# A change to a kernel

A Trainium2 kernel in Tile. Each change is traced through the code before it is run; then its result is given, and at the end why.

## The reference

~~~python
import jax, jax.numpy as jnp
from jax import lax
import numpy as np
D_MODEL = 2048
BATCH = 1
SEQ = 512
DEPTH = 1
D_MIX = D_MODEL
GM_WIDTH = D_MIX // 2
LRU_WIDTH = D_MIX - GM_WIDTH
CHUNK = 128
GM_HEADS = 8
GM_HEAD_DIM = GM_WIDTH // GM_HEADS
LRU_HEADS = 8
LRU_BLOCK = LRU_WIDTH // LRU_HEADS
LRU_CONV = 4
LRU_C = 8.0
FFN_MULT = 3
D_FF = FFN_MULT * D_MODEL
FFN_CONV = 3
IN_COLS = 2 * GM_WIDTH + 2 * LRU_WIDTH
RMS_EPS = 1e-6
LN_EPS = 1e-5
kernel_name = "hymba_style_gmlp_rglru_convffn"
def _rmsnorm(x, g):
    xf = x.astype(jnp.float32)
    y = xf * lax.rsqrt(jnp.mean(xf * xf, axis=-1, keepdims=True) + RMS_EPS)
    return (y * g.astype(jnp.float32)).astype(x.dtype)
def _layernorm(x, g, b):
    xf = x.astype(jnp.float32)
    mu = jnp.mean(xf, axis=-1, keepdims=True)
    xc = xf - mu
    y = xc * lax.rsqrt(jnp.mean(xc * xc, axis=-1, keepdims=True) + LN_EPS)
    return (y * g.astype(jnp.float32) + b.astype(jnp.float32)).astype(x.dtype)
def _causal_dwconv(x, w, b):
    k_width = w.shape[0]
    s = x.shape[1]
    xp = jnp.pad(x, ((0, 0), (k_width - 1, 0), (0, 0)))
    y = b
    for k in range(k_width):
        y = y + xp[:, k:k + s] * w[k]
    return y
def _spatial_gating(z, v_g, v_b, ws, bs):
    u, v = jnp.split(z, 2, axis=-1)
    v = _layernorm(v, v_g, v_b)
    bsz, s, _ = v.shape
    vc = v.reshape(bsz, s // CHUNK, CHUNK, GM_HEADS, GM_HEAD_DIM)
    mask = jnp.tril(jnp.ones((CHUNK, CHUNK), dtype=bool))
    w = jnp.where(mask[None], ws, jnp.zeros((), ws.dtype))
    mixed = jnp.einsum('hts,bcshd->bcthd', w, vc) + bs.T[None, None, :, :, None]
    return u * mixed.reshape(bsz, s, GM_WIDTH)
def _lru_combine(left, right):
    a1, b1 = left
    a2, b2 = right
    return a1 * a2, a2 * b1 + b2
def _rg_lru(x, wa, ba, wx, bx, lam):
    bsz, s, w = x.shape
    xh = x.reshape(bsz, s, LRU_HEADS, LRU_BLOCK)
    r = jax.nn.sigmoid(jnp.einsum('bshi,hij->bshj', xh, wa) + ba).reshape(bsz, s, w)
    i = jax.nn.sigmoid(jnp.einsum('bshi,hij->bshj', xh, wx) + bx).reshape(bsz, s, w)
    log_a = -LRU_C * r.astype(jnp.float32) * jax.nn.softplus(-lam.astype(jnp.float32))
    a = jnp.exp(log_a)
    mult = jnp.sqrt(-jnp.expm1(2.0 * log_a))
    b = mult * (i * x).astype(jnp.float32)
    _, h = lax.associative_scan(_lru_combine, (a, b), axis=1)
    return h.astype(x.dtype)
def setup_inputs(seed: int = 0) -> dict:
    key = jax.random.key(seed)
    ks = jax.random.split(key, 24)
    f32 = jnp.float32
    L = DEPTH
    def nrm(k, shape, scale):
        return jax.random.normal(k, shape, f32) * scale
    x = jax.random.normal(ks[0], (BATCH, SEQ, D_MODEL), f32)
    norm1_g = 1.0 + nrm(ks[1], (L, D_MODEL), 0.05)
    w_in = nrm(ks[2], (L, D_MODEL, IN_COLS), D_MODEL ** -0.5)
    gm_v_g = 1.0 + nrm(ks[3], (L, GM_WIDTH), 0.05)
    gm_v_b = nrm(ks[4], (L, GM_WIDTH), 0.02)
    gm_ws = nrm(ks[5], (L, GM_HEADS, CHUNK, CHUNK), CHUNK ** -0.5)
    gm_bs = 1.0 + nrm(ks[6], (L, GM_HEADS, CHUNK), 0.1)
    lru_conv_w = nrm(ks[7], (L, LRU_CONV, LRU_WIDTH), LRU_CONV ** -0.5)
    lru_conv_b = nrm(ks[8], (L, LRU_WIDTH), 0.02)
    lru_wa = nrm(ks[9], (L, LRU_HEADS, LRU_BLOCK, LRU_BLOCK), LRU_BLOCK ** -0.5)
    lru_ba = nrm(ks[10], (L, LRU_HEADS, LRU_BLOCK), 0.02)
    lru_wx = nrm(ks[11], (L, LRU_HEADS, LRU_BLOCK, LRU_BLOCK), LRU_BLOCK ** -0.5)
    lru_bx = nrm(ks[12], (L, LRU_HEADS, LRU_BLOCK), 0.02)
    a_c = jax.random.uniform(ks[13], (L, LRU_WIDTH), f32, 0.9, 0.999)
    a_base = a_c ** (1.0 / LRU_C)
    lru_lambda = jnp.log(a_base) - jnp.log1p(-a_base)
    gm_out_g = 1.0 + nrm(ks[14], (L, GM_WIDTH), 0.05)
    lru_out_g = 1.0 + nrm(ks[15], (L, LRU_WIDTH), 0.05)
    w_out = nrm(ks[16], (L, D_MIX, D_MODEL), D_MIX ** -0.5)
    norm2_g = 1.0 + nrm(ks[17], (L, D_MODEL), 0.05)
    ffn_w_up = nrm(ks[18], (L, D_MODEL, 2 * D_FF), D_MODEL ** -0.5)
    ffn_conv_w = nrm(ks[19], (L, FFN_CONV, 2 * D_FF), FFN_CONV ** -0.5)
    ffn_conv_b = nrm(ks[20], (L, 2 * D_FF), 0.02)
    ffn_w_down = nrm(ks[21], (L, D_FF, D_MODEL), D_FF ** -0.5)
    final_g = 1.0 + nrm(ks[22], (D_MODEL,), 0.05)
    return {
        "x": x, "norm1_g": norm1_g, "w_in": w_in,
        "gm_v_g": gm_v_g, "gm_v_b": gm_v_b, "gm_ws": gm_ws, "gm_bs": gm_bs,
        "lru_conv_w": lru_conv_w, "lru_conv_b": lru_conv_b,
        "lru_wa": lru_wa, "lru_ba": lru_ba, "lru_wx": lru_wx, "lru_bx": lru_bx,
        "lru_lambda": lru_lambda, "gm_out_g": gm_out_g, "lru_out_g": lru_out_g,
        "w_out": w_out, "norm2_g": norm2_g, "ffn_w_up": ffn_w_up,
        "ffn_conv_w": ffn_conv_w, "ffn_conv_b": ffn_conv_b, "ffn_w_down": ffn_w_down,
        "final_g": final_g,
    }
def reference(x, norm1_g, w_in, gm_v_g, gm_v_b, gm_ws, gm_bs, lru_conv_w, lru_conv_b,
              lru_wa, lru_ba, lru_wx, lru_bx, lru_lambda, gm_out_g, lru_out_g, w_out,
              norm2_g, ffn_w_up, ffn_conv_w, ffn_conv_b, ffn_w_down, final_g):
    for l in range(DEPTH):
        h = _rmsnorm(x, norm1_g[l])
        p = jnp.einsum('bsd,de->bse', h, w_in[l])
        z_gm = p[..., :2 * GM_WIDTH]
        g_lru = p[..., 2 * GM_WIDTH:2 * GM_WIDTH + LRU_WIDTH]
        x_lru = p[..., 2 * GM_WIDTH + LRU_WIDTH:]
        y_gm = _spatial_gating(jax.nn.gelu(z_gm), gm_v_g[l], gm_v_b[l], gm_ws[l], gm_bs[l])
        xr = _causal_dwconv(x_lru, lru_conv_w[l], lru_conv_b[l])
        y_lru = _rg_lru(xr, lru_wa[l], lru_ba[l], lru_wx[l], lru_bx[l], lru_lambda[l])
        y_lru = y_lru * jax.nn.gelu(g_lru)
        y = jnp.concatenate([_rmsnorm(y_gm, gm_out_g[l]), _rmsnorm(y_lru, lru_out_g[l])], axis=-1)
        x = x + jnp.einsum('bse,ed->bsd', y, w_out[l])
        h = _rmsnorm(x, norm2_g[l])
        up = jnp.einsum('bsd,df->bsf', h, ffn_w_up[l])
        up = _causal_dwconv(up, ffn_conv_w[l], ffn_conv_b[l])
        gate, val = jnp.split(up, 2, axis=-1)
        x = x + jnp.einsum('bsf,fd->bsd', jax.nn.gelu(gate) * val, ffn_w_down[l])
    return _rmsnorm(x, final_g)
_drawn_inputs = setup_inputs
def setup_inputs(seed=0):
    import zlib
    import numpy as np
    out = dict(_drawn_inputs(seed))
    spreads = {}
    factors = {'gm_v_g': 3.986, 'gm_v_b': 23.824, 'lru_ba': 24.114, 'lru_bx': 8.0, 'ffn_conv_b': 4.751}
    for name, (base, spread) in spreads.items():
        noise = np.random.default_rng([zlib.crc32(name.encode()), seed]).standard_normal(out[name].shape)
        drawn = base * np.exp(spread * noise) if base else spread * noise
        out[name] = __import__('jax').numpy.asarray(drawn.astype(out[name].dtype))
    for name, factor in factors.items():
        out[name] = (out[name] * factor).astype(out[name].dtype)
    return out
~~~

## The kernel

This version passes the check below.

~~~python
from contextlib import ExitStack
import concourse.bass as bass
import concourse.tile as tile
from concourse import mybir
from concourse._compat import with_exitstack
from concourse.masks import make_identity
F32 = mybir.dt.float32
F32R = mybir.dt.float32r
I32 = mybir.dt.int32
AF = mybir.ActivationFunctionType
ALU = mybir.AluOpType
P = 128
S = 512
D = 2048
KT = D // P
NS = S // P
NH = 8
RMS_EPS = 1e-6
LN_EPS = 1e-5
LOG2E = 1.4426950408889634
LN2_HI = 0.693359375
LN2_LO = -2.12194440e-4
V_N1 = 0
V_CW = V_N1 + 16
V_CB = V_CW + 32
V_BA = V_CB + 8
V_BX = V_BA + 8
V_LAM = V_BX + 8
V_GG = V_LAM + 8
V_LG = V_GG + 8
V_N2 = V_LG + 8
V_FW = V_N2 + 16
V_FB = V_FW + 288
V_END = V_FB + 96
B_U, B_V, B_G, B_X = 0, 2, 4, 6
NG = 12
AHEAD = 600
@with_exitstack
def hybrid_block(ctx: ExitStack, tc: tile.TileContext, x, xT, w_in, w_out, w_up, w_dn, wab, wsT, vec, bs, vgb, fg, out):
    nc = tc.nc
    const = ctx.enter_context(tc.tile_pool(name="const", bufs=1))
    wp = ctx.enter_context(tc.tile_pool(name="wp", bufs=2))
    tp = ctx.enter_context(tc.tile_pool(name="tp", bufs=2))
    rp = ctx.enter_context(tc.tile_pool(name="rp", bufs=4))
    pp = ctx.enter_context(tc.tile_pool(name="pp", bufs=8, space=bass.MemoryType.PSUM))
    def pool(name, side):
        return tc.alloc_tile_pool(name=name, bufs=1, side=side, reuse_waits="tile")
    def bank():
        return pp.tile([P, S], F32, name="ps", tag="ps")
    def tmp(name, n=S):
        return tp.tile([P, S + 4], F32, name=name, tag="t", bufs=15)[:, 0:n]
    vc = const.tile([P, V_END], F32, name="vc")
    with tc.high_priority(offset=2000):
        nc.scalar.dma_start(vc[:, 0:V_CW], vec[:, 0:V_CW])
    zeros = tmp("zeros")
    nc.vector.memset(zeros, 0.0)
    warm = bank()
    for _ in range(3):
        nc.tensor.matmul(warm, lhsT=zeros[:, 0:P], rhs=zeros, start=True, stop=True)
    table = const.tile([P, 1], F32, name="table")
    nc.scalar.activation(table, zeros[:, 0:1], AF.Gelu_apprx_tanh)
    ident = const.tile([P, P], F32, name="ident")
    make_identity(nc, ident)
    ones = const.tile([P, 1], F32, name="ones")
    nc.gpsimd.memset(ones, 1.0)
    def col(at):
        return vc[:, at:at + 1]
    def split(h, l, src):
        nc.scalar.copy(h, src)
        nc.vector.tensor_tensor(l, src, h.bitcast(F32), ALU.subtract)
    def split_scaled(h, l, src, g):
        nc.scalar.activation(h, src, AF.Identity, scale=g)
        nc.vector.scalar_tensor_tensor(l, src, g, h.bitcast(F32), ALU.mult, ALU.subtract)
    def wchunk(src, with_row=None):
        parts = []
        with tc.high_priority(offset=AHEAD):
            raw = wp.tile([P, 4, 512], F32, name="wraw", tag="wraw", bufs=2)
            srcv = src.rearrange("p (a b) -> p a b", a=4)
            if with_row is None:
                nc.sync.dma_start(raw, srcv)
            for i in range(2):
                h = wp.tile([P, 2, 512], F32R, name="wh", tag="wh", bufs=3)
                l = wp.tile([P, 2, 512], F32R, name="wl", tag="wl", bufs=3)
                if with_row is None:
                    split(h, l, raw[:, 2 * i:2 * i + 2])
                else:
                    for kk in range(2):
                        nc.sync.dma_start(raw[:, 2 * i + kk], srcv[:, 2 * i + kk])
                        with_row(2 * i + kk)
                        split(h[:, kk], l[:, kk], raw[:, 2 * i + kk])
                parts.append((h, l))
        return parts
    def mm3(ps, a, b, start, stop):
        ah, al = a
        bh, bl = b
        nc.tensor.matmul(ps, lhsT=ah, rhs=bh, start=start, stop=False)
        nc.tensor.matmul(ps, lhsT=ah, rhs=bl, start=False, stop=False)
        nc.tensor.matmul(ps, lhsT=al, rhs=bh, start=False, stop=stop)
    def sl(pair, *idx):
        return tuple(t[idx] for t in pair)
    def cols(pair, i):
        return tuple(t[:, i * P:(i + 1) * P] for t in pair)
    def project(w, block, act, channel_major, between=None, with_row=None):
        ps = [bank() for _ in range(4)]
        for kc in range(4):
            parts = wchunk(w[block, kc], with_row and (lambda kk: with_row(kc * 4 + kk)))
            for i, wt in enumerate(parts):
                for kk in range(2):
                    k = kc * 4 + i * 2 + kk
                    for j in range(4):
                        if channel_major:
                            a, b = sl(wt, slice(None), kk, slice(j * P, (j + 1) * P)), act[k]
                        else:
                            a, b = cols(act[k], j), sl(wt, slice(None), kk, slice(None))
                        mm3(ps[j], a, b, k == 0, k == KT - 1)
            if between is not None:
                between(kc)
        return ps
    def add_square(acc, y, first):
        if first:
            nc.scalar.activation(acc, y, AF.Square)
        else:
            sq = tmp("sq")
            nc.scalar.activation(sq, y, AF.Square)
            nc.vector.tensor_tensor(acc, acc, sq, ALU.add)
    def rsqrt(dst, v):
        n = v.shape[-1]
        y = tp.tile([P, n], F32, name="rs_y", tag="rs_y")
        t = tp.tile([P, n], F32, name="rs_t", tag="rs_t")
        p = tp.tile([P, n], F32, name="rs_p", tag="rs_p")
        nc.vector.tensor_scalar(t.bitcast(I32), v.bitcast(I32), 1, None, ALU.logical_shift_right)
        nc.vector.tensor_scalar(y.bitcast(I32), t.bitcast(I32), -1.0, float(0x5F3759DF), ALU.mult, ALU.add)
        nc.vector.scalar_tensor_tensor(t, y, -0.5, y, ALU.mult, ALU.mult)
        nc.vector.tensor_tensor(t, t, v, ALU.mult)
        nc.vector.scalar_tensor_tensor(y, t, 1.5, y, ALU.add, ALU.mult)
        nc.vector.tensor_tensor(t, y, y, ALU.mult)
        nc.vector.tensor_tensor(t, t, v, ALU.mult)
        nc.vector.tensor_scalar(p, t, 0.375, -1.25, ALU.mult, ALU.add)
        nc.vector.tensor_tensor(t, t, p, ALU.mult)
        nc.vector.scalar_tensor_tensor(dst, t, 1.875, y, ALU.add, ALU.mult)
    def rms_rstd(dst, sums, width, n):
        m = sums.shape[-1]
        v = tp.tile([P, n], F32, name="rms_v", tag="rms_v")
        if m > 1:
            nc.vector.tensor_reduce(v, sums, mybir.AxisListType.X, ALU.add)
            sums = v
        else:
            sums = sums[:, :, 0]
        nc.vector.tensor_scalar(v, sums, 1.0 / width, RMS_EPS, ALU.mult, ALU.add)
        rsqrt(dst, v)
    def along_free(dst, r):
        ps = bank()
        for st in range(NS):
            b = tp.tile([P, P], F32, name="rb", tag="rb")
            nc.vector.tensor_copy(b, r[:, st:st + 1].to_broadcast([P, P]))
            nc.tensor.transpose(ps[:, st * P:(st + 1) * P], b, ident)
        nc.vector.tensor_copy(dst, ps)
    yl = pool("yl", "left")
    yraw = yl.tile([P, NH, S], F32, name="yraw")
    xp = pool("xp", "left")
    xg = []
    def load_xg(k):
        xt = tmp("xt")
        nc.sync.dma_start(xt, xT[:, k])
        pair = tuple(xp.tile([P, S], F32R, name=f"xg{n}", tag=f"xg{n}", bufs=KT) for n in "hl")
        split_scaled(*pair, xt, col(V_N1 + k))
        xg.append(pair)
    ss1 = const.tile([P, NS, 4], F32, name="ss1")
    rstd1 = const.tile([P, NS], F32, name="rstd1")
    rstd1b = const.tile([P, S], F32, name="rstdb", tag="rstdb")
    xv = x.rearrange("(st p) d -> st p d", p=P)
    rows = []
    def norm1(kc):
        if kc == 1:
            with tc.high_priority(offset=100):
                nc.sync.dma_start(vc[:, V_CW:V_END], vec[:, V_CW:V_END])
                for st in range(NS):
                    rows.append(rp.tile([P, D], F32, name="xs1", tag="r"))
                    nc.sync.dma_start(rows[st], xv[st])
        elif kc == 2:
            for st in range(NS):
                for i in range(4):
                    nc.scalar.activation(tmp("sq"), rows[st][:, i * 512:(i + 1) * 512], AF.Square, accum_out=ss1[:, st, i:i + 1])
            rms_rstd(rstd1, ss1, D, NS)
        elif kc == 3:
            along_free(rstd1b, rstd1)
    px0 = project(w_in, B_X, xg, True, norm1, load_xg)
    hb = const.tile([P, 16], F32, name="hb")
    nc.vector.tensor_scalar(hb, vc[:, V_BA:V_BA + 16], 0.5, None, ALU.mult)
    def small(name):
        return const.tile([P, NH], F32, name=name)
    lam = vc[:, V_LAM:V_LAM + 8]
    nl, nx, nr, ne, c2 = small("nl"), small("nx"), small("nr"), small("ne"), small("c2")
    nc.vector.tensor_scalar(nl, lam, -1.0, 0.0, ALU.mult, ALU.max)
    nc.vector.tensor_scalar(nx, lam, -1.0, None, ALU.mult)
    nc.vector.tensor_tensor(nx, nx, lam, ALU.min)
    nc.vector.tensor_scalar(nx, nx, -87.0, None, ALU.max)
    nc.vector.tensor_scalar(ne, nx, LOG2E, 12582912.0, ALU.mult, ALU.add)
    nc.vector.tensor_scalar(ne, ne, 12582912.0, None, ALU.subtract)
    nc.vector.scalar_tensor_tensor(nr, ne, -LN2_HI, nx, ALU.mult, ALU.add)
    nc.vector.scalar_tensor_tensor(nr, ne, -LN2_LO, nr, ALU.mult, ALU.add)
    nc.vector.tensor_scalar(c2, nr, 1.0 / 5040, None, ALU.mult)
    for f in (720, 120, 24, 6, 2, 1):
        nc.vector.scalar_tensor_tensor(c2, c2, 1.0 / f, nr, ALU.add, ALU.mult)
    nc.vector.tensor_scalar(nx.bitcast(I32), ne, 127.0, 8388608.0, ALU.add, ALU.mult)
    nc.vector.scalar_tensor_tensor(ne, c2, 1.0, nx, ALU.add, ALU.mult)
    nc.vector.tensor_scalar(nr, ne, 2.0, None, ALU.add)
    nc.vector.reciprocal(nr, nr)
    nc.vector.tensor_tensor(nr, ne, nr, ALU.mult)
    nc.vector.tensor_tensor(nx, nr, nr, ALU.mult)
    nc.vector.tensor_scalar(c2, nx, 1.0 / 15, None, ALU.mult)
    for f in (13, 11, 9, 7, 5, 3):
        nc.vector.scalar_tensor_tensor(c2, c2, 1.0 / f, nx, ALU.add, ALU.mult)
    nc.vector.scalar_tensor_tensor(c2, c2, 1.0, nr, ALU.add, ALU.mult)
    nc.vector.scalar_tensor_tensor(c2, c2, 2.0, nl, ALU.mult, ALU.add)
    nc.vector.tensor_scalar(c2, c2, 2.0, None, ALU.mult)
    def padded(ps, scale, pad):
        t = tmp("pad", S + 4)
        nc.gpsimd.memset(t[:, 0:pad], 0.0)
        nc.vector.tensor_tensor(t[:, pad:pad + S], ps, scale, ALU.mult)
        return t
    def taps(dst, t, width, at, step, bias):
        nc.scalar.activation(dst, t[:, width - 1:width - 1 + S], AF.Identity, bias=bias, scale=col(at + (width - 1) * step))
        for i in range(width - 2, -1, -1):
            nc.vector.scalar_tensor_tensor(dst, t[:, i:i + S], col(at + i * step), dst, ALU.mult, ALU.add)
    def lru_in(ps, half):
        xr4 = rp.tile([P, 4, S], F32, name="xr4", tag="r")
        rows = [padded(ps[j], rstd1b, 3) for j in range(4)]
        for j in range(4):
            e = half * 4 + j
            taps(xr4[:, j], rows[j], 4, V_CW + e, 8, col(V_CB + e))
        return xr4
    def lru_gate(xr4, t4, half, j):
        e = half * 4 + j
        gates = []
        with tc.high_priority(offset=300):
            raw = tmp("graw", 2 * P).rearrange("p (a b) -> p a b", a=2)
            nc.gpsimd.dma_start(raw, wab[e])
            ga = tuple(xp.tile([P, 2, P], F32R, name=f"ga{n}", tag=f"ga{n}", bufs=2) for n in "hl")
            split(*ga, raw)
        pair = tuple(yl.tile([P, S], F32R, name=f"xr{n}", tag=f"xr{n}", bufs=2) for n in "hl")
        split(*pair, xr4[:, j])
        for n in range(2):
            ps = bank()
            mm3(ps, sl(ga, slice(None), n, slice(None)), pair, True, True)
            t = tmp("gate")
            nc.scalar.activation(t, ps, AF.Tanh, bias=hb[:, n * 8 + e:n * 8 + e + 1], scale=0.5)
            gates.append(t)
        nc.scalar.activation(t4[:, j], gates[0], AF.Tanh, bias=c2[:, e:e + 1], scale=c2[:, e:e + 1])
        nc.vector.scalar_tensor_tensor(xr4[:, j], gates[1], 1.0, xr4[:, j], ALU.add, ALU.mult)
    sqs = const.tile([P, S], F32, name="sqs")
    def lru_scan(ix4, t4, half):
        s4 = rp.tile([P, 4, S], F32, name="s4", tag="r")
        nc.scalar.activation(s4, t4, AF.Sqrt)
        for j in range(4):
            t, s, b = t4[:, j], s4[:, j], ix4[:, j]
            nc.vector.tensor_scalar(s, s, 1e-18, None, ALU.max)
            q = tmp("q")
            nc.vector.reciprocal(q, s)
            nc.vector.tensor_tensor(q, q, t, ALU.mult)
            nc.vector.tensor_tensor(q, q, s, ALU.add)
            nc.vector.tensor_tensor(b, b, q, ALU.mult)
            nc.vector.tensor_scalar(q, t, 1.0, None, ALU.add)
            nc.vector.reciprocal(s, q)
            nc.vector.scalar_tensor_tensor(b, b, 0.5, s, ALU.mult, ALU.mult)
            nc.vector.scalar_tensor_tensor(t, t, 1.0, s, ALU.subtract, ALU.mult, reverse0=True)
            nc.vector.tensor_tensor_scan(s, t, b, 0.0, ALU.mult, ALU.add)
        return s4
    def lru_out(h4, gl, half):
        for j in range(4):
            e = half * 4 + j
            y = yraw[:, e]
            nc.vector.tensor_tensor(y, h4[:, j], gl[j], ALU.mult)
            add_square(sqs, y, e == 0)
    def gelu_gate(ps):
        gl = []
        for j in range(4):
            g = tmp("g")
            nc.vector.tensor_tensor(g, ps[j], rstd1b, ALU.mult)
            nc.scalar.activation(g, g, AF.Gelu_apprx_tanh)
            gl.append(g)
        return gl
    def gates_of(xr4, half):
        t4 = rp.tile([P, 4, S], F32, name="t4", tag="r")
        return t4, lambda kc: lru_gate(xr4, t4, half, kc)
    xr0 = lru_in(px0, 0)
    t0, step = gates_of(xr0, 0)
    px1 = project(w_in, B_X + 1, xg, True, step)
    xr1 = lru_in(px1, 1)
    h0 = lru_scan(xr0, t0, 0)
    gl0 = gelu_gate(project(w_in, B_G, xg, True))
    lru_out(h0, gl0, 0)
    t1, step = gates_of(xr1, 1)
    gl1 = gelu_gate(project(w_in, B_G + 1, xg, True, step))
    h1 = lru_scan(xr1, t1, 1)
    lru_out(h1, gl1, 1)
    def gelu_rows(b):
        ps = project(w_in, b, xg, False)
        t = rp.tile([P, NS, S], F32, name="uv", tag="r")
        for st in range(NS):
            nc.scalar.activation(t[:, st], ps[st], AF.Gelu_apprx_tanh, scale=rstd1[:, st:st + 1])
        return t
    vv = [gelu_rows(B_V + i) for i in range(2)]
    bn = const.tile([P, NS, 2, 6], F32, name="bn")
    mv = const.tile([P, NS, 2], F32, name="mv")
    rv = const.tile([P, NS], F32, name="rv")
    vvar = const.tile([P, NS], F32, name="vvar")
    for st in range(NS):
        for i in range(2):
            nc.vector.bn_stats(bn[:, st, i], vv[i][:, st])
        nc.vector.bn_aggr(mv[:, st], bn[:, st].rearrange("p a b -> p (a b)"))
    nc.vector.tensor_scalar(vvar, mv[:, :, 1], LN_EPS, None, ALU.add)
    rsqrt(rv, vvar)
    vgb_t = [[tmp("vgb") for _ in range(2)] for _ in range(2)]
    for a in range(2):
        for i in range(2):
            nc.gpsimd.dma_start(vgb_t[a][i], vgb[a:a + 1, i * 512:(i + 1) * 512].broadcast_to([P, 512]))
    for i in range(2):
        for st in range(NS):
            t = vv[i][:, st]
            nc.vector.tensor_scalar(t, t, mv[:, st, 0:1], rv[:, st:st + 1], ALU.subtract, ALU.mult)
            nc.vector.tensor_tensor(t, t, vgb_t[0][i], ALU.mult)
            nc.vector.tensor_tensor(t, t, vgb_t[1][i], ALU.add)
    uu = []
    for i in range(2):
        ps = project(w_in, B_U + i, xg, True)
        t = rp.tile([P, 4, S], F32, name="uu", tag="r")
        for j in range(4):
            nc.vector.tensor_tensor(t[:, j], ps[j], rstd1b, ALU.mult)
            nc.scalar.activation(t[:, j], t[:, j], AF.Gelu_apprx_tanh)
        uu.append(t)
    xp.release()
    yg = pool("yg", "right")
    ygm = [tuple(yg.tile([P, S], F32R, name=f"ygm{n}", tag=f"ygm{n}", bufs=NH) for n in "hl") for _ in range(NH)]
    vp = pool("vp", "right")
    sqg = vp.tile([P, S], F32, name="sqg")
    ylru = []
    for e in range(NH):
        if e < 2:
            pair = tuple(yl.tile([P, S], F32R, name=f"xr{n}", tag=f"xr{n}", bufs=2) for n in "hl")
        else:
            pair = tuple(vp.tile([P, S], F32R, name=f"ylru{n}", tag=f"ylru{n}", bufs=NH - 2) for n in "hl")
        split_scaled(*pair, yraw[:, e], col(V_LG + e))
        ylru.append(pair)
    ws = vp.tile([P, NH, P], F32, name="ws")
    nc.gpsimd.dma_start(ws, wsT.rearrange("p (h t) -> p h t", h=NH))
    nc.gpsimd.affine_select(ws, ws, pattern=[[0, NH], [1, P]], compare_op=ALU.is_ge, fill=0.0, base=0, channel_multiplier=-1)
    bsb = vp.tile([P, NH, P], F32, name="bsb")
    nc.gpsimd.dma_start(bsb.rearrange("p h t -> p (h t)"), bs.broadcast_to([P, NH * P]))
    x2 = [None] * 4
    rstd_l = const.tile([P, NS], F32, name="rstd_l")
    rstd_g = const.tile([P, NS], F32, name="rstd_g")
    def out_proj(d, half, ysrc, rstd, x_in, between=None):
        ps = [bank() for _ in range(NS)]
        for c in range(2):
            parts = wchunk(w_out[d, half * 2 + c])
            for i, wt in enumerate(parts):
                for kk in range(2):
                    e = c * 4 + i * 2 + kk
                    for st in range(NS):
                        mm3(ps[st], cols(ysrc[e], st), sl(wt, slice(None), kk, slice(None)), e == 0, e == NH - 1)
            if between is not None:
                between(c)
        for st in range(NS):
            nc.vector.scalar_tensor_tensor(x_in[:, st], ps[st], rstd[:, st:st + 1], x_in[:, st], ALU.mult, ALU.add)
    def load_x(d):
        t = rp.tile([P, NS, 512], F32, name="x2", tag="r")
        nc.gpsimd.dma_start(t, x.rearrange("(st p) d -> p st d", p=P)[:, :, d * 512:(d + 1) * 512])
        return t
    def channel_rstd(dst, sq):
        ps = bank()
        for st in range(NS):
            nc.tensor.matmul(ps[:, st:st + 1], lhsT=sq[:, st * P:(st + 1) * P], rhs=ones, start=True, stop=True)
        v = const.tile([P, NS, 1], F32, name="sq_s", tag="sq_s")
        nc.vector.tensor_copy(v[:, :, 0], ps[:, 0:NS])
        rms_rstd(dst, v, 1024, NS)
    def spatial(i):
        for j in range(4):
            h = i * 4 + j
            ps = bank()
            for c in range(NS):
                nc.tensor.matmul(ps[:, c * P:(c + 1) * P], lhsT=vv[i][:, c, j * P:(j + 1) * P], rhs=ws[:, h], start=True, stop=True)
            y = uu[i][:, j]
            m = tmp("mix")
            nc.vector.tensor_tensor(m.rearrange("p (c t) -> p c t", c=NS), ps.rearrange("p (c t) -> p c t", c=NS), bsb[:, h:h + 1].broadcast_to([P, NS, P]), ALU.add)
            nc.vector.tensor_tensor(y, y, m, ALU.mult)
            split_scaled(*ygm[h], y, col(V_GG + h))
            add_square(sqg, y, h == 0)
    def lru_norm(c):
        if c == 0:
            channel_rstd(rstd_l, sqs)
        spatial(c)
    x2[0] = load_x(0)
    out_proj(0, 1, ylru, rstd_l, x2[0], lru_norm)
    for d in range(1, 4):
        x2[d] = load_x(d)
        out_proj(d, 1, ylru, rstd_l, x2[d], lambda c: channel_rstd(rstd_g, sqg) if (d, c) == (3, 0) else None)
    vp.release()
    yl.release()
    np_ = pool("np_", "left")
    xn = []
    ss2 = const.tile([P, NS, 4], F32, name="ss2")
    def norm_in(d):
        for st in range(NS):
            sq = tmp("sq")
            nc.scalar.activation(sq, x2[d][:, st], AF.Square, accum_out=ss2[:, st, d:d + 1])
        for j in range(4):
            k = d * 4 + j
            ps = bank()
            for st in range(NS):
                nc.tensor.transpose(ps[:, st * P:(st + 1) * P], x2[d][:, st, j * P:(j + 1) * P], ident)
            pair = tuple(np_.tile([P, S], F32R, name=f"xn{n}", tag=f"xn{n}", bufs=KT) for n in "hl")
            split_scaled(*pair, ps, col(V_N2 + k))
            xn.append(pair)
    for d in range(4):
        out_proj(d, 0, ygm, rstd_g, x2[d], lambda c: norm_in(d - 1) if d and c == 0 else None)
    rstd2 = const.tile([P, NS], F32, name="rstd2")
    rstd2b = const.tile([P, S], F32, name="rstdb", tag="rstdb")
    def last_norm(kc):
        if kc == 0:
            norm_in(3)
            rms_rstd(rstd2, ss2, D, NS)
        elif kc == 2:
            along_free(rstd2b, rstd2)
    yg.release()
    ap = pool("ap", "right")
    def up_gate(g):
        ps = project(w_up, g, xn, True, last_norm if g == 0 else None)
        res = []
        for j in range(4):
            f = g * 4 + j
            t = padded(ps[j], rstd2b, 2)
            c = tmp("c")
            taps(c, t, 3, V_FW + f, 96, col(V_FB + f))
            nc.scalar.activation(c, c, AF.Gelu_apprx_tanh)
            res.append(c)
        return res
    def up_val(g, gates):
        ps = project(w_up, NG + g, xn, True)
        a = tuple(ap.tile([P, 4, S], F32R, name=f"a{n}", tag=f"a{n}", bufs=2) for n in "hl")
        for j in range(4):
            f = 48 + g * 4 + j
            t = padded(ps[j], rstd2b, 2)
            c = tmp("c")
            taps(c, t, 3, V_FW + f, 96, col(V_FB + f))
            nc.vector.tensor_tensor(c, c, gates[j], ALU.mult)
            split(a[0][:, j], a[1][:, j], c)
        return a
    def down(g, a):
        for d in range(4):
            ps = [bank() for _ in range(NS)]
            for i, wt in enumerate(wchunk(w_dn[g, d])):
                for kk in range(2):
                    f = i * 2 + kk
                    for st in range(NS):
                        mm3(ps[st], sl(a, slice(None), f, slice(st * P, (st + 1) * P)), sl(wt, slice(None), kk, slice(None)), f == 0, f == 3)
            for st in range(NS):
                nc.vector.tensor_tensor(x2[d][:, st], x2[d][:, st], ps[st], ALU.add)
    prev = None
    for g in range(NG):
        gates = up_gate(g)
        a = up_val(g, gates)
        if prev is not None and g < NG - 1:
            down(g - 1, prev)
        last, prev = prev, a
    np_.release()
    fp = pool("fp", "left")
    down(NG - 2, last)
    wd = []
    for d in range(4):
        raw = wp.tile([P, 2048], F32, name="wraw", tag="wraw", bufs=2)
        nc.sync.dma_start(raw, w_dn[NG - 1, d])
        pair = tuple(fp.tile([P, 4, 512], F32R, name=f"wd{n}", tag=f"wd{n}", bufs=4) for n in "hl")
        split(*pair, raw.rearrange("p (a b) -> p a b", a=4))
        wd.append(pair)
    fgb = []
    for d in range(4):
        t = tmp("fgb")
        nc.gpsimd.dma_start(t, fg[:, d * 512:(d + 1) * 512].broadcast_to([P, 512]))
        fgb.append(t)
    ss3 = const.tile([P, NS, 5], F32, name="ss3")
    rstd3 = const.tile([P, NS], F32, name="rstd3")
    for st in range(NS):
        last_rows = st == NS - 1
        pieces = [(d, 0, 512) for d in range(4)]
        if last_rows:
            pieces[3:] = [(3, 0, 256), (3, 256, 512)]
        for n, (d, lo, hi) in enumerate(pieces):
            ps = bank()[:, 0:hi - lo]
            for f in range(4):
                mm3(ps, sl(prev, slice(None), f, slice(st * P, (st + 1) * P)), sl(wd[d], slice(None), f, slice(lo, hi)), f == 0, f == 3)
            t = x2[d][:, st, lo:hi]
            nc.vector.tensor_tensor(t, t, ps, ALU.add)
            sq = tmp("sq")
            nc.scalar.activation(sq[:, 0:hi - lo], t, AF.Square, accum_out=ss3[:, st, n:n + 1])
            if last_rows and n < 3:
                nc.gpsimd.tensor_tensor(t, t, fgb[d][:, lo:hi], ALU.mult)
        rms_rstd(rstd3[:, st:st + 1], ss3[:, st:st + 1, 0:len(pieces)], D, 1)
        r = rstd3[:, st:st + 1]
        for n, (d, lo, hi) in enumerate(pieces):
            t = x2[d][:, st, lo:hi]
            if not last_rows or n >= 3:
                nc.vector.scalar_tensor_tensor(t, t, r, fgb[d][:, lo:hi], ALU.mult, ALU.mult)
            elif n % 2:
                nc.vector.tensor_scalar(t, t, r, None, ALU.mult)
            else:
                nc.scalar.mul(t, t, r)
            eng = nc.scalar if last_rows and n % 2 == 0 else nc.sync
            eng.dma_start(out[st * P:(st + 1) * P, d * 512 + lo:d * 512 + hi], t)
    fp.release()
    ap.release()
def kernel(**inputs):
    import numpy as np
    import concourse.bacc as bacc
    from concourse.bass_utils import run_bass_kernel_spmd
    def c(a):
        return np.ascontiguousarray(a)
    i = {k: np.asarray(v) for k, v in inputs.items()}
    x = i["x"][0]
    def rows(a):
        return a.reshape(-1, P).T
    vec = np.concatenate(
        [rows(i["norm1_g"][0])]
        + [rows(i["lru_conv_w"][0, k]) for k in range(4)]
        + [rows(i["lru_conv_b"][0]), rows(i["lru_ba"][0].reshape(-1)), rows(i["lru_bx"][0].reshape(-1)), rows(i["lru_lambda"][0])]
        + [rows(i["gm_out_g"][0]), rows(i["lru_out_g"][0]), rows(i["norm2_g"][0])]
        + [rows(i["ffn_conv_w"][0, k]) for k in range(3)]
        + [rows(i["ffn_conv_b"][0])],
        axis=1,
    )
    arrays = {
        "x": c(x),
        "xT": c(x.T.reshape(KT, P, S).transpose(1, 0, 2)),
        "w_in": c(i["w_in"][0].reshape(4, 4, P, 8, 512).transpose(3, 0, 2, 1, 4)).reshape(8, 4, P, 2048),
        "w_out": c(i["w_out"][0].reshape(4, 4, P, 4, 512).transpose(3, 0, 2, 1, 4)).reshape(4, 4, P, 2048),
        "w_up": c(i["ffn_w_up"][0].reshape(4, 4, P, 24, 512).transpose(3, 0, 2, 1, 4)).reshape(24, 4, P, 2048),
        "w_dn": c(i["ffn_w_down"][0].reshape(NG, 4, P, 4, 512).transpose(0, 3, 2, 1, 4)).reshape(NG, 4, P, 2048),
        "wab": c(np.stack([i["lru_wa"][0], i["lru_wx"][0]], axis=2)),
        "wsT": c(i["gm_ws"][0].transpose(2, 0, 1)).reshape(P, 1024),
        "vec": c(vec),
        "bs": c(i["gm_bs"][0]).reshape(1, 1024),
        "vgb": c(np.stack([i["gm_v_g"][0], i["gm_v_b"][0]])),
        "fg": c(i["final_g"]).reshape(1, D),
    }
    nc = bacc.Bacc("TRN2", target_bir_lowering=False, num_devices=1)
    args = [nc.dram_tensor(n, a.shape, mybir.dt.from_np(a.dtype), kind="ExternalInput").ap() for n, a in arrays.items()]
    args.append(nc.dram_tensor("out", (S, D), F32, kind="ExternalOutput").ap())
    with tile.TileContext(nc) as tc:
        hybrid_block(tc, *args)
    r = run_bass_kernel_spmd(nc, [arrays], core_ids=[0])
    return r.results[0]["out"].reshape(1, S, D)
~~~

## The check

Each version is built for the chip and then run in the instruction-level simulator with its race detector on. The run must end, and the outputs must be finite and agree with the reference within bounds. A version can fail by a data race, a semaphore race, a deadlock, NaN or inf, wrong values, a read of memory that it has not written, or a refusal by the build. The simulator fills memory that was never written with NaN and refuses most reads of bytes that still belong to an earlier tile. Tile gives a tile its slot at its first write; tiles of one tag take their slots in the order in which the code first writes them, while other ready work may be reordered; a deadlock over slots is found when the kernel is built.

## Change 1, to the kernel above

~~~diff
--- before.py
+++ after.py
@@ -52,6 +52,7 @@
     vc = const.tile([P, V_END], F32, name="vc")
     with tc.high_priority(offset=2000):
         nc.scalar.dma_start(vc[:, 0:V_CW], vec[:, 0:V_CW])
+    nc.scalar.dma_start(vc[:, V_CW:V_END], vec[:, V_CW:V_END])
     zeros = tmp("zeros")
     nc.vector.memset(zeros, 0.0)
     warm = bank()
@@ -148,6 +149,11 @@
             sums = sums[:, :, 0]
         nc.vector.tensor_scalar(v, sums, 1.0 / width, RMS_EPS, ALU.mult, ALU.add)
         rsqrt(dst, v)
+    def channel_rstd(dst, sq, width):
+        ps = bank()
+        for st in range(NS):
+            nc.tensor.matmul(ps[:, st:st + 1], lhsT=sq[:, st * P:(st + 1) * P], rhs=ones, start=True, stop=True)
+        rms_rstd(dst, ps[:, 0:NS].rearrange("p (a b) -> p a b", b=1), width, NS)
     def along_free(dst, r):
         ps = bank()
         for st in range(NS):
@@ -159,29 +165,19 @@
     yraw = yl.tile([P, NH, S], F32, name="yraw")
     xp = pool("xp", "left")
     xg = []
+    sqx = const.tile([P, S], F32, name="sqs")
     def load_xg(k):
         xt = tmp("xt")
         nc.sync.dma_start(xt, xT[:, k])
         pair = tuple(xp.tile([P, S], F32R, name=f"xg{n}", tag=f"xg{n}", bufs=KT) for n in "hl")
         split_scaled(*pair, xt, col(V_N1 + k))
         xg.append(pair)
-    ss1 = const.tile([P, NS, 4], F32, name="ss1")
+        add_square(sqx, xt, k == 0)
     rstd1 = const.tile([P, NS], F32, name="rstd1")
     rstd1b = const.tile([P, S], F32, name="rstdb", tag="rstdb")
-    xv = x.rearrange("(st p) d -> st p d", p=P)
-    rows = []
     def norm1(kc):
-        if kc == 1:
-            with tc.high_priority(offset=100):
-                nc.sync.dma_start(vc[:, V_CW:V_END], vec[:, V_CW:V_END])
-                for st in range(NS):
-                    rows.append(rp.tile([P, D], F32, name="xs1", tag="r"))
-                    nc.sync.dma_start(rows[st], xv[st])
-        elif kc == 2:
-            for st in range(NS):
-                for i in range(4):
-                    nc.scalar.activation(tmp("sq"), rows[st][:, i * 512:(i + 1) * 512], AF.Square, accum_out=ss1[:, st, i:i + 1])
-            rms_rstd(rstd1, ss1, D, NS)
+        if kc == 2:
+            channel_rstd(rstd1, sqx, D)
         elif kc == 3:
             along_free(rstd1b, rstd1)
     px0 = project(w_in, B_X, xg, True, norm1, load_xg)
@@ -233,7 +229,7 @@
     def lru_gate(xr4, t4, half, j):
         e = half * 4 + j
         gates = []
-        with tc.high_priority(offset=300):
+        with tc.high_priority(offset=AHEAD):
             raw = tmp("graw", 2 * P).rearrange("p (a b) -> p a b", a=2)
             nc.gpsimd.dma_start(raw, wab[e])
             ga = tuple(xp.tile([P, 2, P], F32R, name=f"ga{n}", tag=f"ga{n}", bufs=2) for n in "hl")
@@ -248,7 +244,7 @@
             gates.append(t)
         nc.scalar.activation(t4[:, j], gates[0], AF.Tanh, bias=c2[:, e:e + 1], scale=c2[:, e:e + 1])
         nc.vector.scalar_tensor_tensor(xr4[:, j], gates[1], 1.0, xr4[:, j], ALU.add, ALU.mult)
-    sqs = const.tile([P, S], F32, name="sqs")
+    sqs = sqx
     def lru_scan(ix4, t4, half):
         s4 = rp.tile([P, 4, S], F32, name="s4", tag="r")
         nc.scalar.activation(s4, t4, AF.Sqrt)
@@ -367,13 +363,6 @@
         t = rp.tile([P, NS, 512], F32, name="x2", tag="r")
         nc.gpsimd.dma_start(t, x.rearrange("(st p) d -> p st d", p=P)[:, :, d * 512:(d + 1) * 512])
         return t
-    def channel_rstd(dst, sq):
-        ps = bank()
-        for st in range(NS):
-            nc.tensor.matmul(ps[:, st:st + 1], lhsT=sq[:, st * P:(st + 1) * P], rhs=ones, start=True, stop=True)
-        v = const.tile([P, NS, 1], F32, name="sq_s", tag="sq_s")
-        nc.vector.tensor_copy(v[:, :, 0], ps[:, 0:NS])
-        rms_rstd(dst, v, 1024, NS)
     def spatial(i):
         for j in range(4):
             h = i * 4 + j
@@ -388,13 +377,13 @@
             add_square(sqg, y, h == 0)
     def lru_norm(c):
         if c == 0:
-            channel_rstd(rstd_l, sqs)
+            channel_rstd(rstd_l, sqs, 1024)
         spatial(c)
     x2[0] = load_x(0)
     out_proj(0, 1, ylru, rstd_l, x2[0], lru_norm)
     for d in range(1, 4):
         x2[d] = load_x(d)
-        out_proj(d, 1, ylru, rstd_l, x2[d], lambda c: channel_rstd(rstd_g, sqg) if (d, c) == (3, 0) else None)
+        out_proj(d, 1, ylru, rstd_l, x2[d], lambda c: channel_rstd(rstd_g, sqg, 1024) if (d, c) == (3, 0) else None)
     vp.release()
     yl.release()
     np_ = pool("np_", "left")
~~~

### Trace

1. The hunks in order.
 - Hunk 1: `nc.scalar.dma_start(vc[:, V_CW:V_END], vec[:, V_CW:V_END])` moves to the start of the kernel, on the ACT queue at ordinary priority. It fills columns 16 to 503 of `vc`.
 - Hunk 2: `channel_rstd(dst, sq, width)` is defined early. It takes one bank of tag `ps`, runs four matmuls into columns 0 to 3, and gives a PSUM view straight to `rms_rstd`.
 - Hunk 3: `sqx`, a [128, 512] tile of `const`, is added under the name `sqs`. `load_xg` gains `add_square(sqx, xt, k == 0)`. `ss1`, `xv`, `rows` and the four `xs1` tiles of tag `r` go. `norm1` now calls `channel_rstd(rstd1, sqx, D)` at `kc == 2`, with `along_free` still at `kc == 3`.
 - Hunk 4: the priority offset in `lru_gate` goes from 300 to 600.
 - Hunk 5: `sqs = sqx` replaces the separate tile.
 - Hunk 6: the old `channel_rstd` and its tile `sq_s` go.
 - Hunks 7 and 8: both later calls pass 1024.

2. The `vc` load. The first DMA covers 0:16 and the second 16:504, with V_END = 16+32+8+8+8+8+8+8+16+288+96 added to V_CW's base: V_CW=16, V_CB=48, V_BA=56, V_BX=64, V_LAM=72, V_GG=80, V_LG=88, V_N2=96, V_FW=112, V_FB=400, V_END=496. The last column is therefore 495, not 503 as step 1 says. The ranges 0:16 and 16:496 are disjoint and cover the tile. The first reader of the second range is `nc.vector.tensor_scalar(hb, vc[:, V_BA:V_BA + 16], ...)`, later in program order, so the tracked dependency makes it wait for the DMA. `load_xg` reads only `col(V_N1 + k)`, columns 0 to 15. This closes.

3. Legality of the new `channel_rstd`. `ps[:, 0:NS].rearrange("p (a b) -> p a b", b=1)` has shape [128, 4, 1]. In `rms_rstd`, `m = 1`, so `sums = sums[:, :, 0]` is [128, 4] and `tensor_scalar(v, sums, ...)` reads PSUM on VectorE and writes SBUF. It is one fp32 PSUM input, which the Trainium skill's PSUM page allows to VectorE. Columns 0 to 3 are exactly those the four matmuls write. Each matmul has `start=True`; by that page this clears bits and leaves the data of the other columns, and nothing accumulates afterwards. The operands are fp32 [128, 128] and [128, 1]. `ones` is written by GpSimd before the first call. This closes.

4. Does the formula match an RMS norm over D? `xt` holds `xT[:, k]`, which is channel k*128+p on partition p and token s along the free dimension. `add_square` is given raw `xt`, not the version scaled by `norm1_g`, so it gathers x squared. The matmul with `lhsT=sq[:, st * P:(st + 1) * P]` and `rhs=ones` sums over partitions and leaves token st*128+m on partition m, column st. That is the layout `rstd1` needs. Dividing by `width = D = 2048` is right when all 16 values of k are in `sqx`.

5. Are all 16 in it when it is read? The loop in `project` is `for kc in range(4)`, first `parts = wchunk(w[block, kc], with_row and (lambda kk: with_row(kc * 4 + kk)))`, then the matmuls, then `between(kc)`.
 - kc = 0: `wchunk` calls `load_xg` for k = 0, 1, 2, 3; k = 0 overwrites `sqx`, the others add. `norm1(0)` does nothing.
 - kc = 1: k = 4 to 7 are added. `norm1(1)` now does nothing.
 - kc = 2: k = 8 to 11 are added. Then `norm1(2)` issues `channel_rstd(rstd1, sqx, D)`. At that point 12 tiles, 1536 channels, are in the sum.
 - kc = 3: k = 12 to 15 are added, after the read in program order. `norm1(3)` only runs `along_free(rstd1b, rstd1)`.
 The removed code read full rows of x from DRAM, so its position at `kc == 2` did not depend on how many channel tiles had been loaded.

6. Could the priority block bring the last four adds ahead of the read? `with tc.high_priority(offset=AHEAD)` around `with_row` changes which ready work goes first. The add for k = 12 writes `sqx`, which the matmuls of `channel_rstd` read earlier in the traced program. That is a write after a read, one of the tracked dependencies, so the add waits. The read gets the 12-tile sum on every schedule. Nothing recomputes `rstd1` afterwards.

7. Size of the effect. x is standard normal, so the computed mean square is about 1536/2048 = 0.75 of the true one, and `rstd1` is about 1/sqrt(0.75) = 1.155 times too large, with a further spread from token to token. Could later normalisation hide it? `rstd1b` multiplies the LRU input, the gate and u before `Gelu_apprx_tanh`, and `rstd1` is the scale in `gelu_rows`. GELU is not homogeneous, and the LRU gates pass through `Tanh` with fixed biases. The later RMS norms and the layer norm remove a common factor but not the change of shape. A deviation of some percent in the mixer output enters `x2` through `out_proj` and reaches `out`. `mm3` takes each operand split in two and spends three matmuls per product, which points to errors far below that. The bound itself is not printed.

8. Slots of tag `t`, 15 buffers. Each k now takes an `xt` and, for k > 0, an `sq`. `xt` is free after the split and the Square; `sq` is free after the VectorE add. The add for k = 12 also waits for the four small matmuls, which need only earlier adds and the PE work before them. Program order is a valid order for all of these, and each holder's release precedes the request that needs its slot well inside 15 tiles. No cycle appears.

9. PSUM slots. Project holds four banks, and `channel_rstd` and `along_free` each take one, so six of eight at most, `warm` having been written earlier and left behind. The `ps` of `channel_rstd` is freed after one VectorE read. This closes.

10. `sqs = sqx`. `lru_out` with e = 0 overwrites the tile by `nc.scalar.activation(acc, y, AF.Square)`; its dependence on the adds and matmuls of the first use is tracked on the same tile. `channel_rstd(rstd_l, sqs, 1024)` then reads all eight terms. No stale part remains, and space falls slightly as `ss1` and `sq_s` go.

11. The offset of 600 in `lru_gate`. `raw` takes a slot of tag `t` in code order and `ga` keeps two buffers, whose readers are the `mm3` calls of the same j. Only the choice among ready work changes. The names `rows` and `xv` that went have no outside reader: `lru_in` makes its own `rows`, and `load_x` rearranges x itself.

12. Weighing. The single fault is the read of `sqx` at `kc == 2` with 12 of 16 channel tiles summed; it is certain on every schedule, finite and fully ordered, so neither a race nor a NaN precedes it. The build finds nothing illegal in the new operands. The forecast is wrong values, with `rstd1` about 15% too large.

Verdict before the run: it gives wrong values (chance of passing: 3 in 100).

### Result

The version gave wrong values.

~~~text
output 0 (1, 512, 2048): relative error 4.174e-02 (under 2e-2 is asked for); farthest at (0, 370, 35): 0.17707648873329163 for -0.038125813007354736
~~~

## Trying a fix

Step 5 found this fault: at `kc == 2`, `sqx` holds 12 of 16 channel tiles. The scale error of step 7 fits the relative error 4.174e-02 against the allowed 2e-2. The repair must put `channel_rstd(rstd1, sqx, D)` after the add for k = 15 and before `along_free`.

~~~diff
--- before.py
+++ after.py
@@ -177,7 +177,6 @@
     rstd1b = const.tile([P, S], F32, name="rstdb", tag="rstdb")
     def norm1(kc):
-        if kc == 2:
+        if kc == 3:
             channel_rstd(rstd1, sqx, D)
-        elif kc == 3:
             along_free(rstd1b, rstd1)
     px0 = project(w_in, B_X, xg, True, norm1, load_xg)
~~~

At `kc == 3` all 16 adds precede the four small matmuls in program order, so `rstd1` divides the full sum by 2048, and `along_free` then reads it. The banks stay at four for the projection plus two. The write of `sqx` in `lru_out` still waits for those matmuls. No add now waits on the read, so slot pressure on tag `t` falls. A second, hidden error in values is the remaining small risk. Chance of passing: 95 in 100.

The patched version passed the check.

The pass confirms that the early read was the fault and that, with it gone, the other hunks hold together; none was tested alone, and the patched version was not run on a chip. The patch cures the fault. Calling `load_xg` for the last four tiles before the read would also complete the sum, if `with_row` then skips them.

## Why change 1 failed

The rule is the code's own: the sum must be complete at the read, and the divisor must count the channels in it. `project` fixes the order, with `with_row` inside `wchunk` and `between` after that chunk's matmuls. Before the change the rule was kept because `norm1` summed full rows of x loaded from DRAM, independent of k.

On a chip. A chip would compute the same short sum and be harmed.

The trace in hindsight. Step 5 decided it, and steps 6 and 7 carried it through. Three statements on `vc` were false. Step 1 said "columns 16 to 503", which step 2 corrected to a last column of 495. Step 2 itself opened with "the second 16:504" and a sum "added to V_CW's base"; the range is 16:496, and the listed terms sum to 496 from 0. Step 1 also speaks of "Hunks 7 and 8"; the diff has seven hunks, and both calls that pass 1024 are in the seventh. None of these touches the verdict. Step 8's "well inside 15 tiles" was not counted; neither the failing run nor the patched version's reported a deadlock.

To carry over. When a statistic from a separate full load is replaced by one accumulated inside a loop, list which iterations have been issued at the point of its read, and compare that count with the divisor.
